# A change to a kernel

A Trainium2 kernel in raw Bass. Each change is traced through the code before it is run; then its result is given, and at the end why.

## The inputs

From the reference program:

~~~python
D_MODEL = 1024
BATCH = 1
SEQ = 512
DEPTH = 1
N_META = 16
CONV_WIDTH = 3
D_CONV = D_MODEL
CONV_GROUPS = 16
SB_HEAD_DIM = 64
SB_HEADS = 16
D_ATTN = SB_HEADS * SB_HEAD_DIM
N_BRANCH = 2
D_IN = 3 * D_CONV + 3 * D_ATTN + N_BRANCH * D_MODEL
D_FF = 2816
Q_BLOCK = 128
RMS_EPS = 1e-6
CHUNK = 64
SSM_WIDTH = 1024
SSM_GROUP = 16
SSM_GROUPS = SSM_WIDTH // SSM_GROUP
SSM_STATE = 64
DT_MIN = 1e-3
DT_MAX = 1e-1
MLA_HEADS = 16
QK_NOPE = 64
QK_ROPE = 32
V_HEAD = 64
Q_LORA = 256
KV_LORA = 256
MLA_WIDTH = MLA_HEADS * V_HEAD
ROPE_BASE = 10000.0
EPS = 1e-6
IN_SPLITS = (SSM_WIDTH, SSM_WIDTH, Q_LORA, KV_LORA, QK_ROPE, MLA_WIDTH, D_MODEL, D_MODEL)
IN_WIDTH = sum(IN_SPLITS)
_drawn_inputs = setup_inputs
def setup_inputs(seed=0):
    out = dict(first_inputs(seed))
    for name, value in second_inputs(seed + 1).items():
        if name != "x":
            out[name + "_2"] = value
    return out
def setup_inputs(seed=0):
    import zlib
    import numpy as np
    out = dict(_drawn_inputs(seed))
    spreads = {}
    factors = {'b_gate': 8.0,
     'b_ada_2': 6.686,
     'g_pre_2': 8.0,
     'ssm_log_dt_2': 34.12,
     'ssm_a_re_2': 64.0,
     'ssm_a_im_2': 24.296,
     'ssm_b_re_2': 36.664,
     'ssm_b_im_2': 37.4,
     'ssm_c_re_2': 35.4,
     'ssm_c_im_2': 37.784,
     'b_glu_2': 62.835,
     'g_q_norm_2': 8.0,
     'g_kv_norm_2': 8.0,
     'g_post_2': 50.31}
    for name, (base, spread) in spreads.items():
        noise = np.random.default_rng([zlib.crc32(name.encode()), seed]).standard_normal(out[name].shape)
        drawn = base * np.exp(spread * noise) if base else spread * noise
        out[name] = __import__('jax').numpy.asarray(drawn.astype(out[name].dtype))
    for name, factor in factors.items():
        out[name] = (out[name] * factor).astype(out[name].dtype)
    return out
~~~

## The kernel

This version passes the check below. Parts that the changes do not touch are left out, as marked.

~~~python
from contextlib import ExitStack
import concourse.bass as bass
from concourse import mybir
import numpy as np
F32 = mybir.dt.float32
F32R = mybir.dt.float32r
I32 = mybir.dt.int32
ALU = mybir.AluOpType
ACT = mybir.ActivationFunctionType
AX = mybir.AxisListType
P = 128
D = 1024
DT = D // P
META = 16
SEQ = 512
L1 = META + SEQ
HALF = L1 // 2
LIVE = META - 4
KEPT = L1 - LIVE
HALFK = KEPT // 2
# ... lines 21 to 23 left out
HEADS = 16
EPS = 1e-6
JOB = 8 * P
N_MIX = 0
N_GATE = N_MIX + 6 * DT
N_OUT = N_GATE + 4 * DT
# ... lines 30 to 40 left out
ROW_MIX = 0
ROW_GATE = ROW_MIX + 8 * DT
ROW_OUT = ROW_GATE + 4 * DT
ROW_UP = ROW_OUT + 2 * DT
AFTER_UP = ROW_UP - N_UP
ROW_ATT = N_ATT + AFTER_UP
ROW_GLU = ROW_ATT + 2 * DT
ROW_MERGE = ROW_GLU + 2 * DT
N_LAST = N_JOBS + AFTER_UP
RAW = 2
SPLIT = 4
# ... lines 52 to 57 stand in the diff
T_SSM = T_U + DT
T_LAT = T_SSM + 3 * DT
T_ATT = T_LAT + 5
T_GLU = T_ATT + 8 * DT
T_MERGE = T_GLU + 2 * DT
T_OUT2 = T_MERGE + 2 * DT
TILES = [(3, 384, 144, 0), (4, 512, 16, 144), (0, LIVE, KEPT, 160), (2, 256, 272, 676), (1, P, 400, 948)]
PIECES = [(3, 384, 144, 0), (4, 512, 16, 144), (0, LIVE, 276, 160), (0, 288, 240, 436), (2, 256, 272, 676),
# ... lines 66 to 68 left out
DIAGONAL = [(160, P - LIVE, LIVE), (948, P, 0), (676, P, 0), (0, P, 0), (144, META, 0)]
KPAD = 5 * P
OUT_AT = 512 - P
COLUMN = [160 - LIVE, 948 - P, 676 - 256, 0 - 384, 144 - 512]
# ... lines 73 to 96 left out
    first = 3 * DT + 3 * m
    return {"f2": first + 1, "g2": first + 2, "h2": first + 3}
class Lin:
    def __init__(self, base, coef=0, reg=None):
        self.base, self.coef, self.reg = base, coef, reg
    def __add__(self, k):
        if isinstance(k, Lin):
            return Lin(self.base + k.base, self.coef + k.coef, self.reg if self.reg is not None else k.reg)
        return Lin(self.base + k, self.coef, self.reg)
    __radd__ = __add__
    def __sub__(self, k):
        return self + (-k)
    def __mul__(self, k):
        return Lin(self.base * k, self.coef * k, self.reg)
    __rmul__ = __mul__
    def __mod__(self, k):
        assert self.coef % k == 0
        return self.base % k
    def __floordiv__(self, k):
        assert self.coef % k == 0
        return Lin(self.base // k, self.coef // k, self.reg)
    @property
    def value(self):
        return self.base if self.reg is None or not self.coef else self.reg * self.coef + self.base
def as_lin(x):
    return x if isinstance(x, Lin) else Lin(x)
def val(x):
    return as_lin(x).value
def positive(x):
    x = as_lin(x)
    return x.base + (x.coef if x.reg is not None else 0) > 0
def slot(turn):
    return as_lin(turn) % 2
def nth(turn):
# ... lines 131 to 137 stand in the diff
    return T_SSM + 2 + 3 * m
def t_turned(m):
    return T_SSM + 3 * m if m else T_SSM - 1
def cols(start, size):
    return bass.ds(as_lin(start).value, size)
def repeat(eng, steps, unroll, body):
    for j in range(unroll):
        body(Lin(j))
    if steps > unroll:
        with eng.Fori(1, steps // unroll) as i:
            for j in range(unroll):
                body(Lin(j, unroll, i))
def halves(ap):
    return ap.rearrange("p (h t) -> p h t", h=2)
def build(nc, weights, cond, params, tokens, bmat, cmat, positions, out):
    ctx = ExitStack()
    with ctx:
# ... lines 155 to 157 left out
        def sb(name, shape, offset, dt=F32):
            return nc.alloc_sbuf_tensor_at(name, shape, dt, offset=BASE + offset)
# ... lines 160 to 166 left out
        XH, XL = act_tile("XH", 0), act_tile("XL", 1)
        YH, YL = act_tile("YH", 2), act_tile("YL", 3)
        OH, OL = act_tile("OH", 4), act_tile("OL", 5)
        MH, ML = act_tile("MH", 6), act_tile("ML", 7)
# ... lines 171 to 174 left out
        F2 = sb("F2", [P, DT * SEQ], U[0])
        X0 = act_tile("X0", 2, F32)
        A0 = U[6]
        LH = sb("LH", [P, SCORE], A0, F32R)
        LL = sb("LL", [P, SCORE], A0 + 5408, F32R)
        AH = sb("AH", [P, SCORE], A0 + 2 * 5408, F32R)
        AL = sb("AL", [P, SCORE], A0 + 3 * 5408, F32R)
# ... lines 182 to 187 stand in the diff
        assert A1 + 9344 <= U[8]
        M0 = U[8]
        E = sb("E", [P, SCORE], M0)
        KS0 = sb("KS0", [P, KPAD], M0 + 5760, F32R)
        KL = sb("KL", [P, KPAD], M0 + 5760 + 2560, F32R)
        M1 = M0 + 5760 + 5120
        CT = sb("CT", [P, L1], M1)
        VT = sb("VT", [P, L1], M1 + 2112)
        CV = sb("CV", [P, L1], M1 + 4224)
        PP = sb("PP", [P, L1 + 2], M1 + 6336)
# ... lines 198 to 207 left out
        NP = params.shape[1]
# ... lines 209 to 211 left out
        PRM = sb("PRM", [P, NP], M2 + 3360)
        M3 = -(-(M2 + 3360 + NP * 4) // 32) * 32
        MB = sb("MB", [P, 24], M3)
# ... lines 215 to 377 left out
        J = [nc.alloc_psum_tensor(f"J{s}", [P, 1024], F32) for s in range(2)]
# ... lines 379 to 384 left out
        JK = [halves(j[:])[:, :, 0:HALFK] for j in J]
# ... lines 386 to 397 left out
        g_pre, g_mix, g_pref, g_ffn, b_gate, cw_mix, cw_ffn = (PARAM[k] for k in (
# ... lines 399 to 401 left out
        in_landed = sem("in_landed")
# ... lines 403 to 411 left out
        job_done = sem("job_done")
        read_out = [sem(f"read_out{s}") for s in range(2)]
# ... lines 414 to 450 left out
        y_lo = sem("y_lo")
        mf_ready = sem("mf_ready")
        m_hi = sem("m_hi")
# ... lines 454 to 543 left out
        def _(sp):
# ... lines 545 to 548 left out
            sp.dma_start(PRM[:], params).then_inc(in_landed, 16)
# ... lines 550 to 558 left out
            def load_row(n, row):
# ... lines 560 to 562 left out
                sp.dma_start(WR[:, s, :], weights[cols(row, 1)].rearrange("a p n -> (a p) n"))                  .then_inc(w_landed[s], 16)
# ... lines 564 to 567 left out
            sp.dma_start(CR[:], cond).then_inc(in_landed, 16)
            repeat(sp, DT, 1, mix)
            load_weights(N_GATE + 2, ROW_GATE - N_GATE)
            def load_ada(i):
# ... lines 572 to 574 left out
                sp.dma_start(AW[i % 2][:], weights[row]).then_inc(ada_landed[i % 2], 16)
            for m in range(DT - 1):
                load_weights(N_GATE + 4 * m + 4, ROW_GATE - N_GATE)
                load_weights(N_GATE + 4 * m + 6, ROW_GATE - N_GATE)
                if m == 0:
                    sp.wait_ge(pv_done, HEADS)
                for i in range(3 * m, 3 * m + 3):
                    load_ada(i)
            def load_one(n):
# ... lines 584 to 586 left out
                sp.dma_start(WR[:, s, :], weights[row]).then_inc(w_landed[s], 16)
            load_one(N_OUT)
            load_one(N_OUT + 1)
            for m in range(DT):
                load_one(N_OUT + 2 + m)
                if m == 0:
                    for i in range(3 * DT - 3, 3 * DT):
                        load_ada(i)
                    sp.wait_ge(job_done, N_OUT)
# ... lines 596 to 618 left out
            def load_us(half):
                for k in range(2):
                    sp.wait_ge(u_stored[k], val(16 * (2 * half + 2)))
                g = slice(half * GROUPS // 2, (half + 1) * GROUPS // 2)
                src = u_dram.rearrange("(g p) j c -> (p j) g c", p=GP)
                sp.dma_start(US[:, g], src[:, g]).then_inc(us_landed[half], 16)
# ... lines 625 to 653 left out
            def load_kernel(m):
                t = t_turned(m) + 1
                sp.wait_ge(read_out[slot(t)], nth(t) + 1)
# ... lines 657 to 681 left out
            def store_gate(m):
                m = as_lin(m)
                sp.wait_ge(raw_gate, val(2 * m + 1))
                sp.dma_start(gate_dram[cols(m, 1)].rearrange("a p n -> (a p) n"), GST[:]).then_inc(gate_stored, 16)
# ... lines 686 to 703 left out
            sp.wait_ge(job_done, N_GLU)
# ... lines 705 to 717 left out
            sp.wait_ge(job_done, N_OUT2)
# ... lines 719 to 725 left out
        def _(pe):
# ... lines 727 to 733 left out
            def job(n, t, xh, xl, ready=None, before=0, start=0, half=HALF, part=0):
                n, t = as_lin(n), as_lin(t)
                s, o = n % SPLIT, J[t % 2]
                if part != WITH_LOW:
                    if positive(t - 1):
                        pe.wait_ge(read_out[slot(t)], nth(t))
                    pe.wait_ge(w_lo, val(n + 1))
                todo = passes(part, xh, xl)
                for k in range(8):
                    w = slice(k * P, (k + 1) * P)
                    if ready is not None:
                        pe.wait_ge(ready, before + k + 1)
                    for i, (ws, xs) in enumerate(todo):
                        for h in range(2):
                            a = k * L1 + start + h * half
                            mm = pe.matmul(o[:, 512 * h:512 * h + half], ws[:, s, w], xs[:, a:a + half],
                                           start=(k == 0 and i == 0 and part != WITH_LOW),
                                           stop=(k == 7 and i == len(todo) - 1 and part != WITH_HIGH))
                if part != WITH_HIGH:
                    mm.then_inc(job_done, 1)
            def real(n, t, part=0):
                n, t = as_lin(n), as_lin(t)
                if part != WITH_LOW:
                    pe.wait_ge(read_out[slot(t)], nth(t))
# ... lines 758 to 765 left out
                if part != WITH_HIGH:
                    mm.then_inc(job_done, 1)
            def two_jobs(n, t, ready, part):
                n, t = as_lin(n), as_lin(t)
                if part == WITH_HIGH:
                    for x in range(2):
                        pe.wait_ge(read_out[slot(t + x)], nth(t + x))
                    pe.wait_ge(w_lo, val(n + 2))
                todo = passes(part, XH, XL)
                for k in range(8):
                    w = slice(k * P, (k + 1) * P)
                    pe.wait_ge(ready, DT + k + 1)
                    for i, (ws, xs) in enumerate(todo):
# ... lines 779 to 784 left out
                        if last:
                            mm.then_inc(job_done, 1)
                        mm = pe.matmul(J[(t + 1) % 2][:, 0:SEQ], ws[:, (n + 1) % SPLIT, w],
                                       xs[:, k * L1 + META:(k + 1) * L1], start=first, stop=last)
                        if last:
                            mm.then_inc(job_done, 1)
# ... lines 791 to 796 left out
            def sum_squares(q, first, last, half=HALF):
                q = as_lin(q)
                pe.wait_ge(sq_done, val(q + 1))
                token_sums(SQ[:, q % 2], 2 * half, first, last).then_inc(sq_summed, 1)
# ... lines 801 to 806 left out
            def spread(e, width, r=RSTD):
# ... lines 808 to 810 left out
                for b in range(n):
                    if width > SEQ:
                        half, at = b // 3, b % 3 * w
# ... lines 814 to 823 left out
            token_sums(FRAW[DT - 1][:, LIVE:], KEPT, True, True, ZH).then_inc(sums_made, 1)
            def scores(h):
# ... lines 826 to 830 left out
                for kt, t0, w, c in PIECES:
                    o, q = Z[:, BEGIN + c:BEGIN + c + w], slice(t0 - LIVE, t0 - LIVE + w)
# ... lines 833 to 835 left out
                for kt, t0, w, c in PIECES:
                    o, q = Z[:, BEGIN + c:BEGIN + c + w], slice(t0 - LIVE, t0 - LIVE + w)
# ... lines 838 to 861 left out
            def values(h, t):
                h, t = as_lin(h), as_lin(t)
                pe.wait_ge(read_out[slot(t)], nth(t))
                pe.wait_ge(a_lo, val(h + 1))
                o = J[t % 2]
                for first, last in ((LIVE, P), (P, L1)):
                    parts = [(kt, max(t0, first), min(t0 + w, last)) for kt, t0, w, c in sorted(TILES)
                             if max(t0, first) < min(t0 + w, last)]
                    for n, (kt, a, b) in enumerate(parts):
                        for x, (vs, ps) in enumerate(((VH, AH), (VH, AL), (VL, AH))):
                            mm = pe.matmul(o[:, OUT_AT + a:OUT_AT + b], vs[:, kt * P:(kt + 1) * P],
                                           ps[:, COLUMN[kt] + a:COLUMN[kt] + b],
                                           start=n == 0 and x == 0, stop=True, skip_group_check=True)
                mm.then_inc(pv_done, 1)
# ... lines 876 to 881 left out
            def mix(m, last=False):
                n, t, h = N_MIX + 2 + 6 * m, T_MIX + 8 * m, 2 * m
                job(n, t + 3, XH, XL)
                pe.wait_ge(read_out[slot(t + 1)], nth(t + 1) + 1)
                pe.wait_ge(read_out[slot(t + 2)], nth(t + 2) + 1)
                scores(h)
                if m.base or m.reg is not None:
                    values(h - 1, t + 4)
                job(n + 1, t + 5, XH, XL, start=LIVE, half=HALFK)
                turn_values(t + 5)
                job(n + 2, t + 6, XH, XL, start=LIVE, half=HALFK)
                accumulate(h)
                pe.wait_ge(v_lo, val(m + 1))
                job(n + 3, t + 7, XH, XL, start=LIVE, half=HALFK)
                scores(h + 1)
                values(h, t + 8)
                job(n + 4, t + 9, XH, XL, start=LIVE, half=HALFK)
                if last:
                    job(n + 5, t + 10, XH, XL, start=LIVE, half=HALFK)
                else:
                    job(n + 5, t + 10, XH, XL)
                accumulate(h + 1)
            job(N_MIX, T_MIX + 1, XH, XL, xh_ready, start=LIVE, half=HALFK, part=WITH_HIGH)
            job(N_MIX + 1, T_MIX + 2, XH, XL, part=WITH_HIGH)
            job(N_MIX, T_MIX + 1, XH, XL, xl_ready, start=LIVE, half=HALFK, part=WITH_LOW)
            job(N_MIX + 1, T_MIX + 2, XH, XL, part=WITH_LOW)
            pe.wait_ge(const_r, 2)
            pe.wait_ge(zeroed_act, 3)
            pe.wait_ge(zeroed, 2)
# ... lines 911 to 929 stand in the diff
                    sum_mod()
            pe.wait_ge(fh_added, 1)
            token_sums(SUM_F, KEPT, True, False, ZF)
            pe.wait_ge(out_step, out_reads(DT - 1)["f2"])
            token_sums(FSQ[DT - 1], KEPT, False, True, ZF).then_inc(sums_made, 1)
            spread(1, KEPT)
# ... lines 936 to 940 left out
            def up(i):
                n, t = N_UP + 2 * i, T_UP + 2 * i
                if i.reg is None and i.base == 0:
# ... lines 944 to 947 left out
                else:
                    job(n, t, XH, XL, start=LIVE, half=HALFK)
                    real(n + 1, t + 1)
            repeat(pe, FT, 2, up)
            for m in range(DT):
                t = T_DOWN + m
                pe.wait_ge(read_out[slot(t)], nth(t))
                for k in range(FT):
# ... lines 956 to 961 left out
                    for i, (ws, xs) in enumerate(((WH, FH), (WH, FL), (WL, FH))):
                        mm = pe.matmul(J[t % 2][:, 0:SEQ], ws[:, n % SPLIT, w], xs[:, k * SEQ:(k + 1) * SEQ],
                                       start=(k == 0 and i == 0), stop=(k == FT - 1 and i == 2))
                    if b % 8 == 7:
                        mm.then_inc(job_done, 1)
# ... lines 967 to 988 left out
            def job2(n, t, xh, xl, ready=None, before=0, part=0):
                n, t = as_lin(n), as_lin(t)
                s, o = n % SPLIT, J[t % 2]
                if part != WITH_LOW:
                    pe.wait_ge(read_out[slot(t)], nth(t))
                    pe.wait_ge(w_lo, val(n + 1))
                todo = passes(part, xh, xl)
                for k in range(8):
                    w = slice(k * P, (k + 1) * P)
                    if ready is not None:
                        pe.wait_ge(ready, before + k + 1)
                    for i, (ws, xs) in enumerate(todo):
# ... lines 1001 to 1003 left out
                if part != WITH_HIGH:
                    mm.then_inc(job_done, 1)
            def first_inputs(ready, part):
                if part == WITH_HIGH:
                    for x in range(2):
                        pe.wait_ge(read_out[slot(t_u(x))], nth(t_u(x)))
                    pe.wait_ge(w_lo, N_U + 2)
                todo = passes(part, X2H, X2L)
                for k in range(8):
                    w = slice(k * P, (k + 1) * P)
                    pe.wait_ge(ready, 2 * DT + k + 1)
                    for x in range(2):
                        for i, (ws, xs) in enumerate(todo):
# ... lines 1017 to 1019 left out
                        if k == 7 and part == WITH_LOW:
                            mm.then_inc(job_done, 1)
# ... lines 1022 to 1027 left out
            def states_in(m):
                t = t_turned(m)
                pe.wait_ge(read_out[slot(t)], nth(t))
# ... lines 1031 to 1036 left out
                pe.wait_ge(read_out[slot(t + 1)], nth(t + 1))
# ... lines 1038 to 1051 left out
            def inputs_in(m):
                t = t_turned(m)
                pe.wait_ge(read_out[slot(t)], nth(t) + 1)
# ... lines 1055 to 1107 left out
            def attend(m):
# ... lines 1109 to 1111 left out
                def gate(j, first, last):
                    o = J[j][:, 512:512 + S2]
                    if first == 0:
                        pe.wait_ge(w_lo, val(n + 2 + 2 * j))
                        if positive(2 * m - 1 + j):
                            pe.wait_ge(raw_gate, val(2 * m - 1 + j))
                    for k in range(first, last):
                        w = slice(k * P, (k + 1) * P)
                        for i, (ws, xs) in enumerate(((WH, X2H), (WH, X2L), (WL, X2H))):
                            mm = pe.matmul(o, ws[:, (n + 1 + 2 * j) % SPLIT, w], xs[:, k * S2:(k + 1) * S2],
                                           start=(k == 0 and i == 0), stop=(k == 7 and i == 2))
                    if last == 8:
                        mm.then_inc(job_done, 1)
                def up(j, turn, xh, xl):
                    pe.wait_ge(read_out[slot(turn)], nth(turn))
# ... lines 1127 to 1145 left out
                up(3, t + 3, LKH, LKL).then_inc(job_done, 1)
# ... lines 1147 to 1163 left out
                def values2(x):
                    pe.wait_ge(read_out[slot(t + 6 + x)], nth(t + 6 + x))
                    pe.wait_ge(read_out[slot(t + 4)], nth(t + 4) + 1)
# ... lines 1167 to 1173 left out
                pe.wait_ge(read_out[slot(t + 1)], nth(t + 1) + 1)
                pe.wait_ge(read_out[slot(t + 2)], nth(t + 2) + 1)
# ... lines 1176 to 1181 left out
                pe.wait_ge(read_out[slot(t + 4)], nth(t + 4))
                pe.wait_ge(read_out[slot(t + 3)], nth(t + 3) + 1)
# ... lines 1184 to 1186 left out
                def z_m(first, last):
# ... lines 1188 to 1193 left out
                    if last == 8:
                        mm.then_inc(job_done, 1)
                pe.wait_ge(read_out[slot(t + 5)], nth(t + 5))
# ... lines 1197 to 1233 left out
        def _(act):
            def split_hi(n):
                n = as_lin(n)
                if n.base >= N_JOBS:
                    return
                act.wait_ge(w_landed[n % RAW], val(16 * (n // RAW) + 16))
                if positive(n - SPLIT + 1):
                    act.wait_ge(job_done, val(n - SPLIT + 1))
                act.activation(WH[:, n % SPLIT, :], WR[:, n % RAW, :], ACT.Copy).then_inc(w_hi, 1)
            def job_result(t, n):
                act.wait_ge(job_done, val(as_lin(n) + 1))
# ... lines 1245 to 1263 left out
            act.wait_ge(in_landed, 32)
            for m in range(DT):
                act.wait_ge(xf_ready, val(m + 1))
                act.activation(XH[:, m * L1:(m + 1) * L1], FRAW[m][:], ACT.Copy).then_inc(xh_ready, 1)
# ... lines 1268 to 1271 left out
            def q_hi(m, t, n):
# ... lines 1273 to 1277 left out
                act.activation(halves(QS[0][0:64]), src[0:64], ACT.Copy, scale=0.125)
                act.activation(halves(QS[1][64:P]), src[64:P], ACT.Copy, scale=0.125).then_inc(qk_hi, 1)
            def k_hi_(t, n):
                src = job_result(t, n)
                act.activation(halves(KS[0][0:64, 0:L1]), src[0:64], ACT.Copy)
                act.activation(halves(KS[0][64:P, 0:L1]), src[0:64], ACT.Copy).then_inc(k_first, 1)
                act.activation(halves(KS[1][64:P, 0:L1]), src[64:P], ACT.Copy)
                act.activation(halves(KS[1][0:64, 0:L1]), src[64:P], ACT.Copy).then_inc(qk_hi, 1)
            q_hi(0, T_MIX + 1, N_MIX)
            split_hi(SPLIT)
            k_hi_(T_MIX + 2, N_MIX + 1)
            def softplus(h):
# ... lines 1290 to 1297 left out
                act.activation(E[:], E[:], ACT.Ln, bias=1.0).then_inc(soft_step, 1)
# ... lines 1299 to 1306 left out
            def weight_exp(h):
                h = as_lin(h)
                act.wait_ge(cum_done, val(h + 1))
                act.wait_ge(lf_lo, val(h + 1))
                act.activation(E[:], ZS, ACT.Exp).then_inc(a_exp, 1)
            def weight_hi(h):
                h = as_lin(h)
                act.wait_ge(a_masked, val(len(DIAGONAL) * (h + 1)))
                if positive(h):
                    act.wait_ge(pv_done, val(h))
                act.activation(AH[:], E[:], ACT.Copy).then_inc(a_hi, 1)
            def head_out(h, m, t):
                h = as_lin(h)
                r = slice(64 * (h % 2), 64 * (h % 2) + 64)
                act.wait_ge(pv_done, val(h + 1))
                act.activation(OH[r, cols(m * L1 + LIVE, KEPT)], JO[as_lin(t) % 2][r], ACT.Copy).then_inc(o_hi, 1)
            def load_exp():
                act.activation(EXP1[:], ONES[:, 0:1], ACT.Exp)
            def mix(m, last=False):
                n, t, h = N_MIX + 2 + 6 * m, T_MIX + 8 * m, 2 * m
                later = m.base or m.reg is not None
                if later:
                    weight_exp(h - 1)
                split_hi(n + 3)
                if later:
                    weight_hi(h - 1)
# ... lines 1333 to 1335 left out
                act.activation(halves(VT[:]), src, ACT.Copy).then_inc(read_out[(t + 3) % 2], 1)
                split_hi(n + 4)
                softplus(h)
                if later:
                    head_out(h - 1, m - 1, t + 4)
# ... lines 1341 to 1343 left out
                if positive(m):
                    act.wait_ge(y_lo, val(m))
                act.activation(halves(CT[:, 0:KEPT]), JK[(t + 5) % 2], ACT.Copy).then_inc(read_out[(t + 5) % 2], 1)
                split_hi(n + 5)
# ... lines 1348 to 1351 left out
                split_hi(n + 6)
                weight_exp(h)
                weight_hi(h)
                act.wait_ge(read_out[slot(t + 7)], nth(t + 7) + 1)
                act.activation(YH[:, cols(m * L1 + LIVE, KEPT)], CT[:, 0:KEPT], ACT.Copy).then_inc(y_hi, 1)
                softplus(h + 1)
                head_out(h, m, t + 8)
                load_exp()
                fail_hi(h + 1)
                if not last:
                    q_hi(m + 1, t + 9, n + 4)
                split_hi(n + 7)
                if not last:
                    split_hi(n + 8)
                    k_hi_(t + 10, n + 5)
# ... lines 1367 to 1400 stand in the diff
                act.wait_ge(job_done, val(n + 1))
                j, g = JK[t % 2], PRM[:, g_mix + m:g_mix + m + 1]
                f = F[:, m * L1 + LIVE:(m + 1) * L1]
                if m == 0:
                    act.wait_ge(ada_done, 3 * DT)
                if m == DT - 1:
                    act.activation(halves(FSQ[m][:]), j, ACT.Square).then_inc(out_step, 1)
                    act.activation(halves(f), j, ACT.Identity, scale=g).then_inc(out_step, 1)
                else:
                    act.activation(halves(f), j, ACT.Identity, scale=g).then_inc(out_step, 1)
                    act.activation(halves(FSQ[m][:]), j, ACT.Square).then_inc(out_step, 1)
                act.wait_ge(out_step, out_reads(m)["f"])
                act.activation(GSQ[m][:], f, ACT.Square).then_inc(out_step, 1)
                if m == 0:
                    act.activation(DTT[:], PRM[:, a_ldt:a_ldt + PAIRS], ACT.Exp).then_inc(trig_out, 1)
# ... lines 1416 to 1423 left out
            for m in range(DT):
                act.wait_ge(h_ready, m + 1)
                act.activation(XH[:, m * L1 + LIVE:(m + 1) * L1], H[:, m * L1 + LIVE:(m + 1) * L1], ACT.Identity,
                               scale=PRM[:, g_pref + m:g_pref + m + 1]).then_inc(xh_ready, 1)
                if m == 3:
                    split_hi(N_UP + 3)
# ... lines 1430 to 1432 left out
            act.activation(halves(R2S[:]), spread_out(2, KEPT), ACT.Copy).then_inc(r2_copied, 1)
            def up(i):
                i = as_lin(i)
                n, t = N_UP + 2 * i, T_UP + 2 * i
                if i.base or i.reg is not None:
                    split_hi(n + 3)
                split_hi(n + 4)
                act.wait_ge(fconv_step, val(3 * i + 3))
                if i.base or i.reg is not None:
                    act.wait_ge(read_out[slot(t - 1)], nth(t - 1) + 1)
                act.activation(VT[:, 0:SEQ], CV[:, 0:SEQ], ACT.Gelu_apprx_tanh).then_inc(gelu_done, 1)
                act.wait_ge(read_out[slot(t + 1)], nth(t + 1) + 1)
                act.activation(FH[:, cols(i * SEQ, SEQ)], CT[:, 0:SEQ], ACT.Copy).then_inc(f_hi, 1)
            repeat(act, BQ_ALIVE, 2, up)
# ... lines 1447 to 1450 left out
            repeat(act, FT - BQ_ALIVE, 2, lambda i: up(i + BQ_ALIVE))
            n = N_DOWN + SPLIT - 1
            for m in range(DT):
                while n < down_slots_after(m):
                    split_hi(n)
# ... lines 1456 to 1465 left out
                act.activation(g_sq, f, ACT.Square, scale=PRM[:, g_ffn + m:g_ffn + m + 1]).then_inc(out_step, 1)
# ... lines 1467 to 1475 left out
            def result2(n, t):
                act.wait_ge(job_done, val(as_lin(n) + 1))
                return J[as_lin(t) % 2][:, 0:S2]
            root(4, S2, RST2)
            for m in range(DT):
                act.wait_ge(xf_ready, val(DT + m + 1))
                act.activation(X2H[:, m * S2:(m + 1) * S2], FRAW[m][:, 0:S2], ACT.Identity,
                               bias=MB[:, m:m + 1]).then_inc(xh_ready, 1)
# ... lines 1484 to 1525 left out
            for k in range(4):
# ... lines 1527 to 1532 left out
                if k == 2:
                    act.wait_ge(trig_in, 2)
                    act.activation(TAB[:], TAB[:], ACT.Sin, scale=PRM[:, a_sgn:a_sgn + 1]).then_inc(trig_out, 1)
# ... lines 1536 to 1556 left out
            def attend(m):
# ... lines 1558 to 1615 left out
                act.wait_ge(job_done, val(n + 2))
# ... lines 1617 to 1619 left out
                act.wait_ge(job_done, val(n + 4))
                act.activation(SGM[:, cols(m * S2, S2)], J[1][:, 512:512 + S2], ACT.Copy).then_inc(raw_gate, 1)
# ... lines 1622 to 1626 left out
            def glu(m):
# ... lines 1628 to 1638 left out
                act.activation(YSH[:, cols(m * S2, S2)], G1[:], ACT.Copy).then_inc(ys_hi, 1)
                act.wait_ge(om_ready, val(2 * m + 2))
                act.activation(OMH[:, cols(m * S2, S2)], OM[:, cols(m * S2, S2)], ACT.Copy).then_inc(om_hi, 1)
            repeat(act, DT, 2, glu)
            def merge(m):
# ... lines 1644 to 1651 left out
                act.activation(G1[:], GSB[x][:], ACT.Sigmoid).then_inc(gate_ready, 1)
                act.activation(G2[:], SGM[:, cols(m * S2, S2)], ACT.Sigmoid).then_inc(gate_ready, 1)
                split_hi(n + 4)
                act.wait_ge(m2_ready, val(m + 1))
                act.activation(M2H[:, cols(m * S2, S2)], G4[:], ACT.Copy).then_inc(m2_hi, 1)
# ... lines 1657 to 1665 left out
        def _(dve):
            def split_lo(n):
                n = as_lin(n)
                if n.base >= N_JOBS:
                    return
                dve.wait_ge(w_hi, val(n + 1))
                dve.tensor_tensor(WL[:, n % SPLIT, :], WR[:, n % RAW, :], WH[:, n % SPLIT, :].bitcast(F32),
                                  ALU.subtract).then_inc(w_lo, 1)
# ... lines 1674 to 1676 left out
            dve.memset(PP[:, 0:2], 0.0).then_inc(zeroed, 1)
# ... lines 1678 to 1692 left out
            def normed(src, g, e, r, count, start=0):
                def normed_lo(k):
                    s = slice(k * L1 + start, (k + 1) * L1)
                    dve.wait_ge(xh_ready, val(count * DT + k + 1))
                    low(XL[:, s], FRAW[k][:, 0:L1 - start], XH[:, s]).then_inc(xl_ready, 1)
# ... lines 1698 to 1715 left out
            dve.wait_ge(in_landed, 32)
# ... lines 1717 to 1764 left out
            def weight_lo(h):
                h = as_lin(h)
                dve.wait_ge(a_hi, val(h + 1))
                low(AL[:], E[:], AH[:]).then_inc(a_lo, 1)
            def head_out(h, m, t):
                h, t = as_lin(h), as_lin(t)
                r = slice(64 * (h % 2), 64 * (h % 2) + 64)
                dve.wait_ge(o_hi, val(h + 1))
                low(OL[r, cols(m * L1 + LIVE, KEPT)], JO[t % 2][r], OH[r, cols(m * L1 + LIVE, KEPT)])\
                    .then_inc(read_out[t % 2], 1)
            def mix(m, last=False):
                n, t, h = N_MIX + 2 + 6 * m, T_MIX + 8 * m, 2 * m
                later = m.base or m.reg is not None
                split_lo(n + 3)
                if later:
                    weight_lo(h - 1)
                split_lo(n + 4)
                softplus(h)
                if later:
                    head_out(h - 1, m - 1, t + 4)
# ... lines 1785 to 1787 left out
                split_lo(n + 5)
# ... lines 1789 to 1791 left out
                dve.wait_ge(job_done, val(n + 3))
                dve.wait_ge(read_out[slot(t + 5)], nth(t + 5) + 1)
                dve.tensor_tensor(halves(PP[:, 2:2 + KEPT]), JK[(t + 6) % 2], halves(CT[:, 0:KEPT]), ALU.mult)\
                   .then_inc(read_out[(t + 6) % 2], 1)
                dve.wait_ge(read_out[slot(t + 6)], nth(t + 6) + 1)
                if later:
                    dve.wait_ge(read_out[slot(t + 7 - 8)], nth(t + 7 - 8) + 1)
                taps(m, cw_mix, DT, conv_step, KEPT)
                split_lo(n + 6)
                weight_lo(h)
                dve.wait_ge(job_done, val(n + 4))
                dve.tensor_tensor(halves(CT[:, 0:KEPT]), JK[(t + 7) % 2], halves(CV[:, 0:KEPT]), ALU.mult)\
                   .then_inc(read_out[(t + 7) % 2], 1)
                softplus(h + 1)
                head_out(h, m, t + 8)
                dve.wait_ge(y_hi, val(m + 1))
                low(YL[:, cols(m * L1 + LIVE, KEPT)], CT[:, 0:KEPT], YH[:, cols(m * L1 + LIVE, KEPT)]).then_inc(y_lo, 1)
# ... lines 1809 to 1811 left out
                split_lo(n + 7)
                if not last:
                    split_lo(n + 8)
                    k_lo(m + 1, t + 10)
            def taps(m, w, tiles, step, width=L1, first=2):
                cv = CV[:, 0:width]
                for k in range(3):
                    tap = PRM[:, cols(w + (2 - k) * tiles + m, 1)]
                    src = PP[:, first - k:first - k + width]
# ... lines 1821 to 1826 left out
            repeat(dve, DT - 2, 2, mix)
            mix(Lin(DT - 2))
            mix(Lin(DT - 1), True)
            ada_steps = [0]
            def modulation(i):
                raw, first, m = AW[i % 2], i % 3 == 0, i // 3
                if i % 3 < 2:
                    width, k0 = 2 * P, 4 * (i % 3)
                    acc = MACC[:, 2 * P * m:2 * P * (m + 1)]
                else:
                    width, k0, first = 4 * P, 2 * (m % 4), m % 4 == 0
                    acc = MLAST[m // 4][:]
                count = JOB // width
                dve.wait_ge(ada_landed[i % 2], 16 * (i // 2 + 1))
                for k in range(count):
                    w, c = raw[:, width * k:width * (k + 1)], CR[:, 2 * (k0 + k):2 * (k0 + k) + 1]
                    if first and k == 0:
                        ins = dve.tensor_scalar(acc, w, c, None, ALU.mult)
                    else:
                        ins = dve.scalar_tensor_tensor(out=acc, in0=w, scalar=c, in1=acc, op0=ALU.mult, op1=ALU.add)
                    if k == count - 1:
                        ins.then_inc(ada_done, 1)
                        dve.wait_ge(ada_done, i + 1)
                    else:
# ... lines 1851 to 1891 stand in the diff
                ins.then_inc(setup, 1)
                dve.wait_ge(setup, steps[0])
            def mul(o, x, y):
                link(dve.tensor_tensor(o, x, y, ALU.mult))
            def add(o, x, y, op=ALU.add):
                link(dve.tensor_tensor(o, x, y, op))
# ... lines 1898 to 1910 left out
            are, aim = PRM[:, a_are:a_are + PAIRS], PRM[:, a_aim:a_aim + PAIRS]
# ... lines 1912 to 1948 left out
            for m in range(DT):
                n, t = N_OUT + m, T_OUT + m
                split_lo(n + 3)
                k, step = slice(m * L1 + LIVE, (m + 1) * L1), out_reads(m)
# ... lines 1953 to 1955 left out
                made = begin(dve.tensor_tensor(SUM_FH[:] if m == 0 else CT[:, 0:KEPT], F[:, k], H[:, k], ALU.mult))
                dve.wait_ge(out_step, step["f2"])
                dve.nop().then_inc(read_out[t % 2], 1)
                if 0 < m < DT - 1:
                    begin(dve.tensor_tensor(SUM_F[:], FSQ[0][:] if m == 1 else SUM_F[:], FSQ[m][:], ALU.add))
                    dve.wait_ge(setup, made)
                    begin(dve.tensor_tensor(SUM_FH[:], SUM_FH[:], CT[:, 0:KEPT], ALU.add))
# ... lines 1963 to 1968 left out
                if m == 4:
                    dve.wait_ge(mod_summed, 1)
                    link(dve.tensor_tensor(MB[:], ZT[:, 0:24], PRM[:, a_bada:a_bada + 24], ALU.add))
                    link(dve.scalar_tensor_tensor(out=GG[:, 0:8], in0=MB[:, 8:16], scalar=1.0,
                                                  in1=PRM[:, a_gpre2:a_gpre2 + 8], op0=ALU.add, op1=ALU.mult))
                    link(dve.tensor_tensor(GG[:, 8:16], MB[:, 16:24], PRM[:, a_gpost2:a_gpost2 + 8], ALU.mult))
# ... lines 1975 to 1994 left out
            for m in range(DT):
# ... lines 1996 to 1999 left out
                dve.tensor_tensor(halves(tmp), r, halves(F[:, k]), ALU.mult).then_inc(t_ready, 1)
# ... lines 2001 to 2004 left out
            for m in range(DT):
                k = slice(m * L1 + LIVE, (m + 1) * L1)
                dve.wait_ge(xh_ready, val(DT + m + 1))
                dve.scalar_tensor_tensor(out=XL[:, k], in0=H[:, k], scalar=PRM[:, g_pref + m:g_pref + m + 1],
                                         in1=XH[:, k].bitcast(F32), op0=ALU.mult, op1=ALU.subtract).then_inc(xl_ready, 1)
            def up(i):
# ... lines 2011 to 2014 left out
                dve.wait_ge(job_done, val(as_lin(n) + 1))
# ... lines 2016 to 2021 left out
                dve.wait_ge(read_out[slot(t)], nth(t) + 1)
# ... lines 2023 to 2028 left out
                dve.wait_ge(job_done, val(n + 2))
# ... lines 2030 to 2035 left out
                low(FL[:, cols(i * SEQ, SEQ)], CT[:, 0:SEQ], FH[:, cols(i * SEQ, SEQ)]).then_inc(f_lo, 1)
            repeat(dve, FT, 2, up)
            n = N_DOWN + SPLIT - 1
            for m in range(DT):
# ... lines 2040 to 2045 left out
                if m % 4 == 3:
                    dve.wait_ge(job_done, val(N_DOWN + FT * (m + 1) // 8))
# ... lines 2048 to 2173 left out
            def low_lat(k):
                dve.wait_ge(xh_ready, val(3 * DT + k + 1))
                s = slice(k % LATT * S2, (k % LATT + 1) * S2)
                low((LQL, LKL)[k // LATT][:, s], [CT, VT][k % 2][:, 0:S2], (LQH, LKH)[k // LATT][:, s]).then_inc(xl_ready, 1)
# ... lines 2178 to 2193 left out
            dve.wait_ge(job_done, N_LAT + 5)
# ... lines 2195 to 2198 left out
            def attend(m):
# ... lines 2200 to 2259 left out
                def gated(x):
                    r = slice(64 * x, 64 * x + 64)
                    dve.wait_ge(pv2_done, val(h + x + 1))
                    dve.wait_ge(read_out[slot(t + 5)], nth(t + 5) + 1)
# ... lines 2264 to 2294 left out
            def glu(m):
# ... lines 2296 to 2298 left out
                dve.wait_ge(job_done, val(n + 2))
                dve.wait_ge(read_out[slot(t)], nth(t) + 1)
# ... lines 2301 to 2306 left out
                dve.tensor_tensor(G1[:], G1[:], SZS[:, cols(m * S2, S2)], ALU.mult).then_inc(glu_step, 1)
                dve.wait_ge(ys_hi, val(m + 1))
                low(YSL[:, cols(m * S2, S2)], G1[:], YSH[:, cols(m * S2, S2)]).then_inc(ys_lo, 1)
                dve.wait_ge(om_hi, val(m + 1))
                low(OML[:, cols(m * S2, S2)], OM[:, cols(m * S2, S2)], OMH[:, cols(m * S2, S2)]).then_inc(om_lo, 1)
            repeat(dve, DT, 2, glu)
            def merge(m):
                n, t = N_MERGE + 2 * m, T_MERGE + 2 * m
                split_lo(n + 3)
                dve.wait_ge(job_done, val(n + 1))
# ... lines 2317 to 2321 left out
                dve.wait_ge(job_done, val(n + 2))
# ... lines 2323 to 2325 left out
                dve.wait_ge(read_out[slot(t + 1)], nth(t + 1) + 1)
                dve.wait_ge(read_out[slot(t)], nth(t) + 1)
                dve.tensor_tensor(G4[:], G4[:], G3[:], ALU.add).then_inc(m2_ready, 1)
                dve.wait_ge(m2_hi, val(m + 1))
                low(M2L[:, cols(m * S2, S2)], G4[:], M2H[:, cols(m * S2, S2)]).then_inc(m2_lo, 1)
# ... lines 2331 to 2343 left out
        def _(pool):
# ... lines 2345 to 2348 left out
            pool.affine_select(out=STAGE[:, 0, :], in_=STAGE[:, 0, :], compare_op=ALU.is_ge, fill=0.0,
                               base=0, pattern=[[-1, P]], channel_multiplier=1).then_inc(consts, 1)
            pool.affine_select(out=IDENT[:], in_=IDENT[:], compare_op=ALU.is_equal, fill=0.0,
                               base=0, pattern=[[-1, P]], channel_multiplier=1).then_inc(consts, 1)
# ... lines 2353 to 2471 left out
            pool.wait_ge(job_done, N_DOWN)
# ... lines 2473 to 2513 left out
            for x in range(2):
# ... lines 2515 to 2517 left out
                pool.affine_select(out=v, in_=v, compare_op=ALU.is_equal, fill=0.0, base=96,
# ... lines 2519 to 2522 left out
PARAM = {}
# ... lines 2524 to 2536 left out
SIGN = np.concatenate([np.full(64, 0.5), np.tile(np.repeat([-1.0, 1.0], 16), 2)]).astype(np.float32)
def kernel(**inputs):
# ... lines 2539 to 2559 left out
    wq = a["w_q_up_2"][0].reshape(256, HEADS // 2, 2, 96)
# ... lines 2561 to 2563 left out
    wkv = a["w_kv_up_2"][0].reshape(256, HEADS, 128)
# ... lines 2565 to 2567 left out
    glu = blocks(a["w_glu_2"][0])
    stream += [
        blocks(u_s), blocks(z_s), blocks(q_lat), blocks(kv_lat), blocks(kr),
        interleave(up, blocks(z_m)),
        interleave(glu[8:], glu[:8]),
        interleave(blocks(gl_s), blocks(gl_m), blocks(a["w_br_ssm_2"][0]), blocks(a["w_br_mla_2"][0])),
        blocks(a["w_out_2"][0]),
# ... lines 2575 to 2580 stand in the diff
        ("conv_w_ffn", a["conv_w_ffn"]),
        ("b_ada", a["b_ada_2"]), ("g_pre_2", a["g_pre_2"]), ("g_post_2", a["g_post_2"]),
        ("g_lat", np.concatenate([a["g_q_norm_2"], a["g_kv_norm_2"]])), ("b_glu", a["b_glu_2"]),
        ("a_re", a["ssm_a_re_2"]), ("a_im", a["ssm_a_im_2"]), ("log_dt", np.repeat(a["ssm_log_dt_2"], NS)),
        ("ssm_d", np.tile(a["ssm_d_2"].reshape(GROUPS, GP), (1, SUB))),
        ("inv_freq", INV_FREQ), ("sign", SIGN),
    ]
# ... lines 2588 to 2593 left out
    cond = np.repeat(tiles(a["c_2"]), 2, axis=1)
# ... lines 2595 to 2601 left out
    arrays = {"weights": weights, "cond": cond, "params": params, "tokens": tokens,
# ... lines 2603 to 2609 left out
~~~

## The check

Each version is built for the chip and then run in the instruction-level simulator with its race detector on. The run must end, and the outputs must be finite and agree with the reference within bounds. A version can fail by a data race, a semaphore race, a deadlock, NaN or inf, wrong values, a read of memory that it has not written, or a refusal by the build. The simulator fills memory that was never written with NaN and refuses most reads of bytes that still belong to an earlier tile.

## Change 1, to the kernel above

~~~diff
--- before.py
+++ after.py
@@ -52,6 +52,7 @@
 T_MIX = 0
 T_GATE = T_MIX + 8 * DT + 2
 T_OUT = T_GATE + 4 * DT
+T_LAST_VALUES = T_GATE + 3
 T_UP = T_OUT + DT
 T_DOWN = T_UP + 2 * FT
 T_U = T_DOWN + DT
@@ -131,7 +132,14 @@
     return (as_lin(turn) // 2).value
 def t_gate(m, j):
     m = as_lin(m)
-    return T_GATE + (-1, 0, 1, 3)[j] if m.reg is None and m.base == 0 else T_GATE + 4 * m + j
+    if m.reg is None and m.base < 2:
+        return T_GATE + ((-1, 0, 1, 5), (2, 4, 6, 7))[m.base][j]
+    return T_GATE + 4 * m + j
+def n_gate(m, j):
+    m = as_lin(m)
+    if m.reg is None and m.base < 2:
+        return N_GATE + ((0, 1, 2, 5), (3, 4, 6, 7))[m.base][j]
+    return N_GATE + 4 * m + j
 def t_u(m):
     return T_U + m if m < DT - 1 else T_SSM + 1
 def t_zs(m):
@@ -182,6 +190,7 @@
         LATER = sb("LATER", [P, LATERS], A0 + 3 * 5408)
         assert 4 * SCORE <= 5408
         A1 = A0 + 4 * 5408
+        GATE1 = sb("GATE1", [P, KEPT], A1)
         QS = [sb("QS0", [P, KEPT], A1, F32R), sb("QS1", [P, KEPT], A1 + 2112, F32R)]
         VH = sb("VH", [P, 5 * P], A1 + 4224, F32R)
         VL = sb("VL", [P, 5 * P], A1 + 6784, F32R)
@@ -911,19 +920,19 @@
             repeat(pe, DT - 2, 2, mix)
             mix(Lin(DT - 2))
             mix(Lin(DT - 1), True)
+            pe.wait_ge(y_lo, DT)
+            job(n_gate(0, 2), t_gate(0, 2), YH, YL, start=LIVE, half=HALFK)
+            job(n_gate(1, 0), t_gate(1, 0), XH, XL, start=LIVE, half=HALFK)
+            values(HEADS - 1, T_LAST_VALUES)
+            job(n_gate(1, 1), t_gate(1, 1), XH, XL, start=LIVE, half=HALFK)
+            pe.wait_ge(read_out[slot(T_LAST_VALUES)], nth(T_LAST_VALUES) + 1)
+            job(n_gate(0, 3), t_gate(0, 3), OH, OL, start=LIVE, half=HALFK)
+            job(n_gate(1, 2), t_gate(1, 2), YH, YL, start=LIVE, half=HALFK)
+            job(n_gate(1, 3), t_gate(1, 3), OH, OL, start=LIVE, half=HALFK)
             def gates(m):
-                n = N_GATE + 4 * m
-                if m.reg is None and m.base == 0:
-                    pe.wait_ge(y_lo, DT)
-                    job(n + 2, t_gate(m, 2), YH, YL, start=LIVE, half=HALFK)
-                    values(HEADS - 1, T_GATE + 2)
-                    pe.wait_ge(read_out[slot(T_GATE + 2)], nth(T_GATE + 2) + 1)
-                else:
-                    job(n, t_gate(m, 0), XH, XL, start=LIVE, half=HALFK)
-                    job(n + 1, t_gate(m, 1), XH, XL, start=LIVE, half=HALFK)
-                    job(n + 2, t_gate(m, 2), YH, YL, start=LIVE, half=HALFK)
-                job(n + 3, t_gate(m, 3), OH, OL, start=LIVE, half=HALFK)
-            repeat(pe, DT, 1, gates)
+                for j, (xh, xl) in enumerate(((XH, XL), (XH, XL), (YH, YL), (OH, OL))):
+                    job(n_gate(m, j), t_gate(m, j), xh, xl, start=LIVE, half=HALFK)
+            repeat(pe, DT - 2, 1, lambda m: gates(m + 2))
             for m in range(DT):
                 job(N_OUT + m, T_OUT + m, MH, ML, m_lo if m == 0 else None, start=LIVE, half=HALFK)
                 if m == 1:
@@ -1367,34 +1376,43 @@
             repeat(act, DT - 2, 2, mix)
             mix(Lin(DT - 2))
             mix(Lin(DT - 1), True)
+            def gate(m, j, g):
+                t = t_gate(m, j)
+                act.wait_ge(job_done, val(as_lin(n_gate(m, j)) + 1))
+                act.activation(halves(g[:, 0:KEPT]), JK[as_lin(t) % 2], ACT.Sigmoid,
+                               bias=PRM[:, cols(b_gate + j * DT + m, 1)]).then_inc(read_out[as_lin(t) % 2], 1)
+            def mixed_hi(m):
+                act.wait_ge(mf_ready, val(m + 1))
+                act.activation(MH[:, cols(m * L1 + LIVE, KEPT)], PP[:, 2:2 + KEPT], ACT.Copy).then_inc(m_hi, 1)
+            act.wait_ge(y_lo, DT)
+            gate(Lin(0), 0, CT)
+            split_hi(N_GATE + 4)
+            gate(Lin(0), 1, CV)
+            split_hi(N_GATE + 5)
+            weight_exp(HEADS - 1)
+            weight_hi(HEADS - 1)
+            split_hi(N_GATE + 6)
+            act.wait_ge(read_out[slot(t_gate(0, 2))], nth(t_gate(0, 2)) + 1)
+            gate(Lin(1), 0, CT)
+            head_out(HEADS - 1, DT - 1, T_LAST_VALUES)
+            split_hi(N_GATE + 7)
+            gate(Lin(1), 1, GATE1)
+            split_hi(N_GATE + 8)
+            mixed_hi(Lin(0))
+            split_hi(N_GATE + 9)
+            split_hi(N_GATE + 10)
+            mixed_hi(Lin(1))
             def gates(m):
                 n = N_GATE + 4 * m
-                first = m.base == 0 and m.reg is None
                 for j, g in enumerate((CT, CV)):
                     t = t_gate(m, j)
-                    if not first:
-                        split_hi(n + 3 + j)
-                    act.wait_ge(job_done, val(as_lin(n) + j + 1))
-                    if first:
-                        act.wait_ge(y_lo, DT)
-                    else:
-                        act.wait_ge(read_out[slot(t - 2)], nth(t - 2) + 1)
-                    act.activation(halves(g[:, 0:KEPT]), JK[as_lin(t) % 2], ACT.Sigmoid,
-                                   bias=PRM[:, cols(b_gate + j * DT + m, 1)])\
-                       .then_inc(read_out[as_lin(t) % 2], 1)
-                    if first:
-                        split_hi(n + 4 + j)
-                if first:
-                    weight_exp(HEADS - 1)
-                    weight_hi(HEADS - 1)
-                    split_hi(n + 6)
-                    head_out(HEADS - 1, DT - 1, T_GATE + 2)
-                else:
-                    split_hi(n + 5)
-                    split_hi(n + 6)
-                act.wait_ge(mf_ready, val(m + 1))
-                act.activation(MH[:, cols(m * L1 + LIVE, KEPT)], PP[:, 2:2 + KEPT], ACT.Copy).then_inc(m_hi, 1)
-            repeat(act, DT, 1, gates)
+                    split_hi(n + 3 + j)
+                    act.wait_ge(read_out[slot(t - 2)], nth(t - 2) + 1)
+                    gate(m, j, g)
+                split_hi(n + 5)
+                split_hi(n + 6)
+                mixed_hi(m)
+            repeat(act, DT - 2, 1, lambda m: gates(m + 2))
             for m in range(DT):
                 n, t = N_OUT + m, T_OUT + m
                 split_hi(n + 3)
@@ -1851,41 +1869,57 @@
                         ada_steps[0] += 1
                         ins.then_inc(ada_step, 1)
                         dve.wait_ge(ada_step, ada_steps[0])
-            def gates(m):
-                n = N_GATE + 4 * m
-                first = m.base == 0 and m.reg is None
-                ta, tb, tc, td = (as_lin(t_gate(m, j)) for j in range(4))
-                if not first:
-                    split_lo(n + 3)
-                split_lo(n + 4)
-                split_lo(n + 5)
-                if first:
-                    weight_lo(HEADS - 1)
-                dve.wait_ge(job_done, val(n + 3))
+            def gated_conv(m):
+                m = as_lin(m)
+                ta, tc = as_lin(t_gate(m, 0)), as_lin(t_gate(m, 2))
+                dve.wait_ge(job_done, val(as_lin(n_gate(m, 2)) + 1))
                 dve.wait_ge(read_out[slot(ta)], nth(ta) + 1)
                 if positive(m):
                     dve.wait_ge(mf_ready, val(m))
                 dve.tensor_tensor(halves(VT[:, 0:KEPT]), JK[tc % 2], halves(CT[:, 0:KEPT]), ALU.mult)\
                    .then_inc(read_out[tc % 2], 1)
-                split_lo(n + 6)
-                if first:
-                    head_out(HEADS - 1, DT - 1, T_GATE + 2)
-                dve.wait_ge(job_done, val(n + 4))
+            def mixed(m, gate):
+                m = as_lin(m)
+                tb, tc, td = (as_lin(t_gate(m, j)) for j in (1, 2, 3))
+                dve.wait_ge(job_done, val(as_lin(n_gate(m, 3)) + 1))
                 dve.wait_ge(read_out[slot(tb)], nth(tb) + 1)
                 if positive(m):
                     dve.wait_ge(m_lo, val(m))
-                dve.tensor_tensor(halves(PP[:, 2:2 + KEPT]), JK[td % 2], halves(CV[:, 0:KEPT]), ALU.mult)\
+                dve.tensor_tensor(halves(PP[:, 2:2 + KEPT]), JK[td % 2], halves(gate[:, 0:KEPT]), ALU.mult)\
                    .then_inc(read_out[td % 2], 1)
                 dve.wait_ge(read_out[slot(td)], nth(td) + 1)
                 dve.wait_ge(read_out[slot(tc)], nth(tc) + 1)
                 dve.tensor_tensor(PP[:, 2:2 + KEPT], PP[:, 2:2 + KEPT], VT[:, 0:KEPT], ALU.add).then_inc(mf_ready, 1)
                 dve.wait_ge(m_hi, val(m + 1))
                 low(ML[:, cols(m * L1 + LIVE, KEPT)], PP[:, 2:2 + KEPT], MH[:, cols(m * L1 + LIVE, KEPT)]).then_inc(m_lo, 1)
-                if first:
-                    dve.wait_ge(in_landed, 32)
+            split_lo(N_GATE + 4)
+            split_lo(N_GATE + 5)
+            weight_lo(HEADS - 1)
+            gated_conv(0)
+            split_lo(N_GATE + 6)
+            head_out(HEADS - 1, DT - 1, T_LAST_VALUES)
+            split_lo(N_GATE + 7)
+            mixed(0, CV)
+            split_lo(N_GATE + 8)
+            dve.wait_ge(in_landed, 32)
+            for i in range(3):
+                modulation(i)
+            split_lo(N_GATE + 9)
+            gated_conv(1)
+            split_lo(N_GATE + 10)
+            mixed(1, GATE1)
+            for i in range(3, 6):
+                modulation(i)
+            def gates(m):
+                n = N_GATE + 4 * m
+                for k in (3, 4, 5):
+                    split_lo(n + k)
+                gated_conv(m)
+                split_lo(n + 6)
+                mixed(m, CV)
                 for i in range(3):
                     modulation(3 * m.base + i)
-            repeat(dve, DT, DT, gates)
+            repeat(dve, DT - 2, DT - 2, lambda m: gates(m + 2))
             steps = [0]
             def link(ins):
                 steps[0] += 1
@@ -2575,6 +2609,7 @@
     ]
     weights = np.concatenate([jobs(s) for s in stream])
     assert weights.shape[0] == N_LAST
+    weights[ROW_GATE + 3:ROW_GATE + 6] = weights[[ROW_GATE + 4, ROW_GATE + 5, ROW_GATE + 3]]
     vectors = [
         ("g_pre_mix", a["g_pre_mix"]), ("g_post_mix", a["g_post_mix"]), ("g_pre_ffn", a["g_pre_ffn"]),
         ("g_post_ffn", a["g_post_ffn"]), ("b_gate", a["b_gate"]), ("conv_w_mix", a["conv_w_mix"]),
~~~

### Trace

1. The hunks in order.
   - Constants: `T_LAST_VALUES = T_GATE + 3`. With DT=8, T_GATE=66, so it is 69.
   - `t_gate`, and the new `n_gate`: own turn and job tables for m=0 and m=1.
   - `GATE1`: an SBUF alias at A1, over `QS0`.
   - PE: the gate jobs of m=0,1 are written out, then a loop over m=2..7.
   - ACT: `gate`, `mixed_hi`, a written-out prologue with splits N_GATE+4..+10, then a loop.
   - DVE: `gated_conv`, `mixed`, a prologue with splits +4..+10 and modulations 0..5, then a loop.
   - Host: weight rows ROW_GATE+3..+5 are permuted.
   - SP, the loader, is not touched.

2. Turns. `t_gate(0,·)` = 65, 66, 67, 71 and `t_gate(1,·)` = 68, 70, 72, 73, with values at 69. Each turn from 65 to 73 is used once, and m=2 starts at 66+8=74. PE issues 65 and 66 in the last mix (t+9, t+10 with t=56), then 67, 68, 69, 70, 71, 72, 73. The order is monotone.

3. Jobs. `n_gate(0,·)` = +0, +1, +2, +5 and `n_gate(1,·)` = +3, +4, +6, +7. PE issues +2, +3, +4, +5, +6, +7, so `job_done` counts match the numbers. New rows 3, 4, 5 hold old rows 4, 5, 3, that is (1,0), (1,1), (0,3). These are exactly jobs +3, +4, +5. The right-hand side is a fancy index, hence a copy, so the swap is sound.

4. `read_out` increments. Slot 1: 65 on ACT, 67 on DVE (`gated_conv(0)`), 69 on DVE (`head_out`), 71 on DVE (`mixed(0)`), 73 on DVE. Slot 0: 66, 68, 70 on ACT and 72 on DVE. Is 65 ordered before 67? `gated_conv(0)` waits for `read_out[1]` at nth(65)+1 = 33, which closes it. Before job 73 PE waits for nth(73)=36, met by 71's release. Job 72 waits for 36 on slot 0, met by 70's release.

5. Buffers. CT: `gate(Lin(1), 0, CT)` overwrites gate 0, but ACT first waits `read_out[slot(t_gate(0, 2))]` at 34, incremented by the DVE read of CT. GATE1: 516*4 = 2064 bytes, inside the 2112 before QS1. Does it overwrite a live QS0? ACT waits for `job_done` of N_GATE+4, a PE job behind every `scores`, and matmuls complete in program order. QS0 is dead by then. At m=2, CV is rewritten after `read_out` of turn 73, which follows `mixed(0)` on DVE. VT and PP: `gated_conv(1)` waits `mf_ready` ≥ 1 and `mixed(1)` waits `m_lo` ≥ 1, as before.

6. Split numbering. The last mix has n = N_GATE-4 and ends with `split_hi(n + 7)` = N_GATE+3. The prologue does +4..+10, and m=2 continues with n+3 = +11. DVE is the same. The last m=7 reaches +34 = N_OUT+2, and the output loop takes N_OUT+3. No number is skipped.

7. Is the order of splits against the SP stream still satisfiable? SP program order is:
   - `load_weights(N_GATE + 2, ...)`: +2, +3.
   - m=0: `load_weights(N_GATE + 4 * m + 4, ...)` and `+ 6`: +4, +5, +6, +7. Then `sp.wait_ge(pv_done, HEADS)` and `load_ada(0)`, `load_ada(1)`, `load_ada(2)`.
   - m=1: +8, +9, +10, +11, then ada 3, 4, 5.
   
   That each call loads a pair follows from the stride of 2 and from `load_one(N_OUT)` following +31.

8. `load_ada(2)` writes `AW[i % 2]` = AW[0], the buffer that `modulation(0)` reads through `raw = AW[i % 2]`. The lines of `load_ada` before the DMA are left out. What must they contain? Between `load_ada(1)` and `load_ada(2)` no other SP code stands, and nothing printed before them on SP depends on `modulation(0)`: the earlier waits concern weight splits up to about +5 and `pv_done`. The earlier version passes a race detector, so the write-after-read on AW[0] has to be ordered inside `load_ada`, by a wait that only DVE's finished `modulation(0)` meets (`ada_done` ≥ 1 fits). The Trainium skill's page on DMA says the same of the mechanism: a semaphore wait sits on the issuing sequencer before dispatch. So SP issues neither ada 2 nor anything behind it until `modulation(0)` is done.

9. In the old DVE order m=0 did splits +4, +5, +6, then modulations 0..2. All of +4..+7 are loaded ahead of ada 2, so the order was consistent. Old m=1 did +7..+10 and then modulations 3..5, with +8..+10 loaded ahead of ada 3. That was consistent too.

10. The new DVE order is `split_lo(N_GATE + 7)`, `mixed(0, CV)`, `split_lo(N_GATE + 8)`, `dve.wait_ge(in_landed, 32)`, then `modulation(0)`. Follow +8: `split_lo` waits `w_hi` ≥ N_GATE+9. ACT's `split_hi(N_GATE + 8)` waits `w_landed[n % RAW]` at 16*(n//2)+16. On that slot loads come in steps of 2 (..., +4, +6, +8), so this value needs the DMA of +8 itself. SP issues it only after `load_ada(2)`.

11. The cycle is: DVE at `split_lo(N_GATE + 8)` needs ACT's `split_hi(N_GATE + 8)`. ACT needs SP's load of +8. SP stands in `load_ada(2)` and needs DVE's `modulation(0)`. `modulation(0)` is behind `split_lo(N_GATE + 8)` on the in-order DVE. Could another path free it? `w_landed` is raised by SP's weight loads alone as printed, and `ada_done` by `modulation`. Nothing breaks the ring, on any schedule.

12. Does something stop the run earlier? Reaching this point: `weight_hi(15)` and the PE values job need only earlier splits, +4 needs job +0, and +7 needs job +3, whose wait is turn 66's release on ACT. `mixed(0)` needs job +5, whose weights are split by then, and turn 69's release. `mixed_hi(0)` comes after `split_hi(N_GATE + 8)` on ACT, while `mixed(0)` waits `m_hi` ≥ 1. So DVE in fact stops already inside `mixed(0)`, waiting for ACT, which waits for the load of +8. This corrects the place in step 11, not the ring: `modulation(0)` is still behind it. `pv_done` = 16 is reached, so SP does get to `load_ada(2)`.

13. Remaining places: the loops from m=2 keep modulation 3m+i in step with the loads, and operands and engines are those used before. No race or wrong value was found ahead of the stop. The one inferred link is the wait inside `load_ada`, forced by the reuse of AW[0]. The forecast is that the kernel hangs around weight tile N_GATE+8, with SP, ACT and DVE waiting in a circle.

Verdict before the run: it deadlocks (chance of passing: 4 in 100).

### Result

The version deadlocked.

~~~text
DeadlockException: Deadlock detected!
simulate(): machine quiescent with 7 timeline(s) still parked — deadlock:
  Core 0: DVE waits for ACT, ACT waits for SP, SP waits for DVE.
  The program has branches, so an instruction said to be still to come may never run.
  Core 0: DVE is stuck at I-11713 (TensorTensor, kernel.py:1693): m_hi (Sem156) is 0 and must be >= 1. ACT I-9513 (Activation, kernel.py:1386) would add 1, but comes 2 instructions after I-9510, where ACT is stuck; 3 more instructions would add to it.
  Core 0: ACT is stuck at I-9510 (EventSemaphore, just before kernel.py:1251): w_landed0 (Sem110) is 448 and must be >= 464. SP I-391 (DMACopy, kernel.py:564) would add 16, but comes 1 instruction after I-389, where SP is stuck; 46 more instructions would add to it.
  Core 0: SP is stuck at I-389 (DMACopy, kernel.py:584): ada_done (Sem170) is 0 and must be >= 1. DVE I-11724 (TensorScalarPtr, kernel.py:1864) would add 1, but comes 6 instructions after I-11713, where DVE is stuck; 23 more instructions would add to it.
  Core 0: PL is stuck at I-14206 (EventSemaphore, just before kernel.py:2415): pow_ready (Sem202) is 0 and must be >= 1. DVE I-12141 (EventSemaphore, just before kernel.py:1974) would add 1, but comes 234 instructions after I-11713, where DVE is stuck; 1 more instruction would add to it.
  Core 0: PE is stuck at I-4048 (EventSemaphore, just before kernel.py:758): read_out0 (Sem115) is 36 and must be >= 37. ACT I-9527 (Activation, kernel.py:1382) would add 1, but comes 11 instructions after I-9510, where ACT is stuck; 67 more instructions would add to it.
~~~

## Trying a fix

Steps 10 to 12 found it: DVE wants `m_hi` 1, ACT `w_landed0` 464 for `split_hi(N_GATE + 8)`, SP `ada_done` 1. Both engines must therefore pass `mixed` 0, and DVE modulations 0 to 2, before split +8; moving either split alone leaves a ring.

~~~diff
--- before.py
+++ after.py
@@ -1398,6 +1398,6 @@
             split_hi(N_GATE + 7)
             gate(Lin(1), 1, GATE1)
+            mixed_hi(Lin(0))
             split_hi(N_GATE + 8)
-            mixed_hi(Lin(0))
             split_hi(N_GATE + 9)
             split_hi(N_GATE + 10)
@@ -1901,8 +1901,8 @@
             split_lo(N_GATE + 7)
             mixed(0, CV)
-            split_lo(N_GATE + 8)
             dve.wait_ge(in_landed, 32)
             for i in range(3):
                 modulation(i)
+            split_lo(N_GATE + 8)
             split_lo(N_GATE + 9)
             gated_conv(1)
~~~

`mixed(0, CV)` and `modulation(0)` now need no tile past +7, so SP passes `load_ada(2)` and loads +8. Splits +8 and +9 free the slots for +10 and +11, and ada 3 follows before `modulation(3)`. Split order and every count stay. The remaining risk is a race that the deadlock hid, mainly `GATE1` over storage placed in left-out lines; its reads end in `mixed(1, GATE1)`. A pass is likely. Chance of passing: 87 in 100.

The patched version passed the check.

The run confirms the cure: the ring is gone, and the race that the forecast feared over `GATE1` did not appear; the patched version was not run on a chip. The cause's "must therefore pass `mixed` 0, and DVE modulations 0 to 2" is too strong: `modulation(0)` alone meets `ada_done` 1, and modulations ahead of `mixed(0, CV)` would serve too. Given up is split +8 ahead of that work; neither hunk ran alone.

## Why change 1 failed

The rule comes from SP's printed order and the message: SP queues tile +8 behind ada load 2, so `modulation(0)` may not wait, on DVE or through ACT, for anything that needs tile +8. The earlier kernel was protected because its m=0 split only up to `n + 6` before modulations 0 to 2. A chip would hang too: these are real semaphore waits, and the Trainium skill's hang-debugging page lists unsatisfiable waits as a cause.

The trace in hindsight. The forecast of a deadlock was right, and steps 8 to 12 decided it. Step 11 has a false place, "DVE at `split_lo(N_GATE + 8)`": DVE stops earlier, in `mixed(0, CV)`, as step 12 corrected and the message confirms. Step 8 inferred the wait in the left-out lines of `load_ada`, and the message settles it. Step 7's pairwise loading was also inferred, from strides, and the value of `w_landed0` fits it. PE's wait is nth(74), so turns 65 to 73 were all issued, as step 2 laid out. PE had reached the first wait of its loop from m=2; the loops of step 13 ran only in the patched version, which passed.

To carry over. When uses of loaded data, such as weight splits, are moved ahead on the consumers while the loader's program order stays, list the loader's order, and check that no split or result the consumer needs before it frees a shared buffer depends on a load queued behind that buffer's refill.
